# A change to a kernel

A Trainium2 kernel in raw Bass. Each change is traced through the code before it is run; then its result is given, and at the end why.

## The inputs

From the reference program:

~~~python
D_MODEL = 1024
BATCH = 1
SEQ = 256
DEPTH = 2
HEAD_DIM = 64
NSA_HEADS = 8
NSA_GROUPS = 2
NSA_HPG = NSA_HEADS // NSA_GROUPS
CMP_LEN = 32
CMP_STRIDE = 16
CMP_HIDDEN = 256
SEL_BLK = 64
N_SEL = 16
WINDOW = 512
DSA_HEADS = 8
DSA_KV_RANK = 128
IDX_HEADS = 8
IDX_DIM = 64
DSA_TOPK = 256
DIFF_HEADS = 8
DIFF_DIM = 64
D_FF = 4 * D_MODEL
NUM_BUCKETS = 32
MAX_DISTANCE = 128
REL_HEADS = NSA_HEADS + DSA_HEADS
QBLK = 128
N_EVEN = (DEPTH + 1) // 2
N_ODD = DEPTH // 2
ALPHA = (2 * DEPTH) ** 0.25
BETA = (8 * DEPTH) ** -0.25
NEG_INF = -1e30
BIG = 1e9
EPS = 1e-5
NSA_Q = NSA_HEADS * HEAD_DIM
NSA_KV = 2 * NSA_GROUPS * HEAD_DIM
NSA_GATE = NSA_HEADS * 3
DSA_Q = DSA_HEADS * HEAD_DIM
EVEN_SIZES = (NSA_Q, NSA_KV, NSA_KV, NSA_KV, NSA_GATE, DSA_Q, DSA_KV_RANK, IDX_HEADS * IDX_DIM, IDX_DIM, IDX_HEADS)
EVEN_IN = sum(EVEN_SIZES)
EVEN_OUT = NSA_Q + DSA_HEADS * HEAD_DIM
ODD_IN = 3 * DIFF_HEADS * 2 * DIFF_DIM
ODD_OUT = DIFF_HEADS * 2 * DIFF_DIM
DEPTH_2 = 1
CONV_W = 5
def setup_inputs(seed=0):
    out = dict(first_inputs(seed))
    for name, value in second_inputs(seed + 1).items():
        if name != "x":
            out[name + "_2"] = value
    return out
def setup_inputs(seed=0):
    import zlib
    import numpy as np
    out = dict(_drawn_inputs(seed))
    spreads = {}
    factors = {'nsa_pe_k': 19.988,
     'dsa_kv_norm': 8.0,
     'diff_subln': 8.0,
     'dn_out_norm_2': 11.687,
     'q_norm_2': 27.356,
     'k_norm_2': 27.284,
     'norm_mix_post_2': 3.6,
     'norm_mlp_pre_2': 13.642,
     'norm_mlp_post_2': 51.804}
    for name, (base, spread) in spreads.items():
        noise = np.random.default_rng([zlib.crc32(name.encode()), seed]).standard_normal(out[name].shape)
        drawn = base * np.exp(spread * noise) if base else spread * noise
        out[name] = __import__('jax').numpy.asarray(drawn.astype(out[name].dtype))
    for name, factor in factors.items():
        out[name] = (out[name] * factor).astype(out[name].dtype)
    return out
~~~

## The kernel

This version passes the check below. Parts that the changes do not touch are left out, as marked.

~~~python
import math
from contextlib import ExitStack
from functools import partial
import numpy as np
import concourse.bass as bass
from concourse import mybir
F32 = mybir.dt.float32
F32R = mybir.dt.float32r
ALU = mybir.AluOpType
ACT = mybir.ActivationFunctionType
AX_X = mybir.AxisListType.X
ROOTS = "natural_log_exp_and_others"
P = 128
D = 1024
KT = D // P
SEQ = 256
QT = SEQ // P
DFF = 4 * D
META = 16
# ... lines 20 to 29 left out
SCALE = 64 ** -0.5
# ... lines 31 to 57 left out
    at = np.where(dist >= 0, t5_bucket(dist), NUM_BUCKETS)
# ... lines 59 to 92 left out
class Signal:
# ... lines 94 to 104 left out
    def up(self, *name):
        self.counts[self.on] += 1
        if name:
            self.also(*name)
        return self.sems[self.on], 1
    def also(self, *name):
        here = (self.sems[self.on], self.counts[self.on])
        assert self.counting or self.told[name][1] == here[1], name
        self.told[name] = here
    def at(self, *name):
        return self.told.get(name, (None, 1)) if self.counting else self.told[name]
# ... lines 116 to 122 left out
    def up(self, name):
        if name not in self.sems:
            self.sems[name] = self.ctx.enter_context(self.nc.semaphore(f"in_{name}"))
        self.counts[name] = self.counts.get(name, 0) + 1
        return self.sems[name], 16
    def at(self, name, times=1):
        return self.sems.get(name), 16 * times
# ... lines 130 to 136 left out
    def take(self, e, name, signal, *told, hold=False):
        i = self.free.pop(0)
        if self.emptied[i] is not None:
            of, what = self.emptied[i]
            e.wait_ge(*of.at(*what))
        self.emptied[i] = (signal, told)
        self.by_name[name] = i
        if not hold:
            self.free.append(i)
        return self.t[i]
# ... lines 147 to 158 left out
        self.at, self.top = 0, 0
    def take(self, name, *shape, rows=P, dtype=F32, at=None):
        n = int(np.prod(shape))
        if at is None:
            at, self.at = self.at, self.at + -(-n // 8) * 8
        assert self.base + 4 * (at + n) <= self.end, (name, at, n, (self.end - self.base) // 4)
        self.top = max(self.top, at + n)
        t = self.nc.alloc_sbuf_tensor_at(name, [P, n], dtype, offset=self.base + 4 * at)
        a = t[0:rows, :]
        if len(shape) == 2:
            return a.rearrange("p (a b) -> p a b", a=shape[0])
        if len(shape) == 3:
            return a.rearrange("p (a b c) -> p a b c", a=shape[0], b=shape[1])
        return a
# ... lines 173 to 213 left out
        at, n = at_n
        w = w[:, at * n:at * n + n, :]
    return np.ascontiguousarray(w).reshape(P, -1)
def program(nc, I, out):
    ctx = ExitStack()
    with ctx:
        mem = Memory(nc)
        pe, act, vec, pool = (Signal(nc, ctx, n) for n in ("tensor", "scalar", "vector", "gpsimd"))
# ... lines 222 to 227 left out
        eps6 = mem.take("eps6", 1)
# ... lines 229 to 260 left out
        bias = mem.take("bias", 16, SEQ)
# ... lines 262 to 320 left out
        after = late_at + (6 + 2 * LEVELS) * P
        a_log_row, dtb_row = mem.take("a_log_row", 8, at=after), mem.take("dtb_row", 8, at=after + 8)
        qk_norm_row = mem.take("qk_norm_row", 2, 64, at=after + 16)
# ... lines 324 to 445 left out
        def rsqrt(e, dst, src, scale, eps, *told):
            n = src.shape[0]
            e.activation(dst, src, ACT.Ln, bias=eps[0:n, 0:1], scale=scale).then_inc(*act.up())
            e.wait_ge(*act.now())
            e.activation(dst, dst, ACT.Exp, scale=-0.5).then_inc(*act.up(*told))
# ... lines 451 to 663 left out
        def pair_copy(e, dst, name, i0, scale=1.0):
# ... lines 665 to 672 left out
        def ev_scalar(e):
# ... lines 674 to 692 left out
            for t in range(QT):
                e.activation(sq[:, t, :], ps.of(("kv", t))[:, 0:P], ACT.Square, accum_out=stats[:, 0, t:t + 1]).then_inc(
# ... lines 695 to 774 left out
        def ev_vector(e):
# ... lines 776 to 778 left out
            e.memset(eps6, 1e-6).then_inc(*vec.up("ones"))
# ... lines 780 to 864 left out
            e.tensor_reduce(cst[:, 0, :], z, AX_X, ALU.max).then_inc(*vec.up())
# ... lines 866 to 868 left out
            e.tensor_tensor(z, z, cst[:, 0, :].unsqueeze(2).broadcast_to([P, QT * 8, NCMP]), ALU.subtract).then_inc(
                *vec.up("pc_max"))
            e.wait_ge(*act.at("pc"))
            e.tensor_reduce(cst[:, 1, :], z, AX_X, ALU.add).then_inc(*vec.up())
# ... lines 873 to 880 left out
            e.tensor_tensor(z, z, cst[:, 3, :].unsqueeze(2).broadcast_to([P, QT * 8, NCMP]), ALU.mult).then_inc(
# ... lines 882 to 892 left out
        def ev_gpsimd(e):
# ... lines 894 to 913 left out
            e.wait_ge(*landed.at("bias", 2))
            e.tensor_copy(bc[:, 0:8, 0:first], bias[:, 0:8, P + CMP_LEN - 1::CMP_STRIDE]).then_inc(*pool.up())
            e.tensor_copy(bc[:, 8:16, :], bias[:, 0:8, CMP_LEN - 1::CMP_STRIDE][:, :, 0:NCMP]).then_inc(*pool.up("bc"))
# ... lines 917 to 1125 left out
        def attention_scalar(e):
            def turn_copy(u):
                unit_turn_scalar(e, u, slot_free(u, pe, "values"))
            for d in range(8):
# ... lines 1130 to 1138 left out
                if d >= 1:
                    if d < 3:
                        e.wait_ge(*pe.at("product", "dq1", d - 1))
                        e.activation(dqT[:, d + 1, :], ps.of(("dq1", d - 1))[:, 0:SEQ], ACT.Copy, scale=SCALE).then_inc(
# ... lines 1143 to 1184 left out
        def attention_vector(e):
# ... lines 1186 to 1202 left out
            def mask_bias(h):
                if h < 8:
                    if h >= 2:
                        e.wait_ge(*vec.at("z", DSA0 + h - 2))
                    e.tensor_tensor(dbias[:, h % 2, 0:P], bias[:, 8 + h, P:SEQ], taken[:, 0:P], ALU.add).then_inc(
# ... lines 1208 to 1269 left out
        def attention_gpsimd(e):
            def mask_bias(h):
                e.tensor_tensor(dbias[:, h % 2, P:UC], bias[:, 8 + h, :], taken[:, P:UC], ALU.add).then_inc(
# ... lines 1273 to 1307 left out
        def feature_high(e, by, tag, t, i, dst, halves_, at, rows=P):
# ... lines 1309 to 1311 left out
        def feature_low(e, tag, t, i, dst, halves_, at, rows=P):
# ... lines 1313 to 1328 left out
        def norm_scalar(e, tag, c0):
            g, b = mod_cols[:, 0, :], mod_cols[:, 1, :]
            for t in range(QT):
# ... lines 1332 to 1338 left out
                e.activation(n_tok[:, t, 512:D], y_tmp[:, t, 512:D], ACT.Identity, scale=rstd, bias=shift).then_inc(
# ... lines 1340 to 1355 left out
        def add_half(e, tag, t, half, x_ready=None):
# ... lines 1357 to 1364 left out
        def residual_half(e, tag, sub, t, half, x_ready=None):
# ... lines 1366 to 1446 left out
        def mlp_scalar(e, tag, base, tmp, beside={}):
            end = len(WEIGHTS)
            round_weights(e, base + 2)
            for step in range(N_UP + LAG):
                if step < N_UP:
# ... lines 1452 to 1458 left out
                    e.activation(r_, r_, ACT.Square).then_inc(*act.up())
# ... lines 1460 to 1566 left out
        def diff_scalar(e):
            def copy_pair(i, part):
# ... lines 1569 to 1574 left out
                e.activation(dst[:, s:s + 2, :], ps.of(("pair", i, part))[:, :].rearrange("p (a b) -> p a b", a=2),
                             ACT.Copy, scale=SCALE if part == 0 else 1.0).then_inc(*act.up("pair", i, part))
# ... lines 1577 to 1626 left out
        def diff_vector(e):
# ... lines 1628 to 1631 left out
            def pair_norm(i):
                e.wait_ge(*act.at("o_root", i))
                e.tensor_tensor(o_tok[:, i % 2].rearrange("p (a b) -> p a b", a=4),
                                ps.of(("o2", i))[:, :].rearrange("p (a b) -> p a b", a=4),
                                o_st[:, i % 2, 1].unsqueeze(2).broadcast_to([P, 4, P]), ALU.mult).then_inc(
# ... lines 1637 to 1646 left out
            e.tensor_reduce(lam_c[:, 0:2], lam_p.rearrange("p (a d) -> p a d", a=2), AX_X, ALU.add).then_inc(
# ... lines 1648 to 1691 left out
        mem.at = after_cols
# ... lines 1693 to 1703 left out
        kv_tok = mem.take("kv_tok", 3, 2, 512)
        z_tok = mem.take("z_tok", QT, 512)
        aqk_at = mem.at
        aqk = mem.take("aqk", 3, 10, 64)
        assert mem.at <= late_at, (mem.at, late_at)
        BUFS = ("a", "qk", "aT", "qk_last", "x", "xT", "w", "bv", "bek", "kdec", "qdec", "s")
        mem.at = two_at
# ... lines 1711 to 1713 left out
        assert mem.at <= two_at + KT * L2 + D + 12 * (L2 + 4)
# ... lines 1715 to 1720 left out
        meta_bufs = [{**{n: mem.take(f"d{d}_{n}_meta", 4, META, at=early_at[d] + 3 * 512 + i * 64)
                         for i, n in enumerate(("a", "aT", "w"))},
                      "x": mem.take(f"d{d}_x_meta", 8, META, at=early_at[d] + 3 * 512 + 3 * 64),
# ... lines 1724 to 1727 left out
        mem.at = phase_base + 4640
        aT = mem.take("aT", 4, SEQ)
        akT = mem.take("akT", 2, L2)
        rot_at = mem.at
# ... lines 1732 to 1739 stand in the diff
        za = [mem.take(f"za{i}", 2, L2, at=aqk_at + i * 2 * L2) for i in range(2)]
        paT = [mem.take(f"paT{i}", 2, UC, at=(rot_at, aqk_at + 4 * L2)[i]) for i in range(2)]
        ast = [mem.take(f"ast{i}", 2, 4, at=rot_at + 2 * UC + 8 * i) for i in range(2)]
        assert 4 * L2 + 2 * UC <= 3 * 10 * 64 and 2 * QT * 4 * 64 <= 2 * UC + 32 + 480
# ... lines 1744 to 1755 stand in the diff
        post_mlp = mem.take("post_mlp", D)
        st3 = mem.take("st3", QT, 16)
        relu_end = mem.take("relu_end", 2, 512)
        post_mix = mem.take("post_mix", D, at=after + 336)
# ... lines 1760 to 1762 left out
        EVERY = slice(0, L2)
        def rows_of(t):
            return slice(TOK_AT[t], TOK_AT[t] + TT_ROWS[t])
        mix_pre = col("mix_pre", 0, KT)
        def meta_tensor(e):
            features_tensor(e, "b2", 2, meta_n, (act, act), META, act)
        def meta_norm_scalar(e):
            e.wait_ge(*landed.at("late", LATE))
            e.activation(meta_n, meta_x, ACT.Square, accum_out=rms[0:META, 0, 2:3]).then_inc(*act.up())
            e.wait_ge(*act.now())
            rsqrt(e, rms[0:META, 1, 2:3], rms[0:META, 0, 2:3], 1.0 / D, eps6)
            e.wait_ge(*act.now())
            e.activation(meta_n, meta_x, ACT.Copy, scale=rms[0:META, 1, 2:3]).then_inc(*act.up("normed", "b2", 2))
# ... lines 1776 to 1785 left out
        def two_norms_scalar(e):
            for t in range(QT):
# ... lines 1788 to 1792 left out
                e.activation(n_tok[:, t, 0:512], x_tok[:, t, 0:512], ACT.Square, accum_out=sums[:, 0:1]).then_inc(*act.up())
                e.wait_ge(*act.now())
                e.activation(stats[:, t, 20:21], sums[:, 0:1], ACT.Identity, bias=eps6, scale=1.0 / D).then_inc(*act.up())
                e.wait_ge(*vec.at("x", "m1", t, 1))
                e.activation(n_tok[:, t, 512:D], x_tok[:, t, 512:D], ACT.Square, accum_out=sums[:, 1:2]).then_inc(*act.up())
# ... lines 1798 to 1811 left out
        def two_norms_vector(e):
# ... lines 1813 to 1827 left out
            def second_norm(t):
                e.wait_ge(*act.at("rms", t))
                e.tensor_scalar(n_tok[:, t, 512:D], x_tok[:, t, 512:D], rms[:, 1, t:t + 1], None, ALU.mult).then_inc(
# ... lines 1831 to 1867 left out
        def rows_tensor(e, kv):
            for t in (2, 0, 1):
# ... lines 1870 to 1874 left out
                m.then_inc(*pe.up("kv_tok", kv, t))
        def rows_scalar(e, kv):
            for t in (2, 0, 1):
                r = TT_ROWS[t]
                e.wait_ge(*pe.at("kv_tok", kv, t))
                e.activation(kv_tok[0:r, t, kv, :], ps.of(("kv_tok", kv, t))[0:r, :], ACT.Copy).then_inc(
                    *act.up("kv_tok", kv, t))
        def in_tensor(e, axial, ahead):
# ... lines 1883 to 1901 left out
            for t in range(3):
                b = ps.take(e, ("akv", t), act, "akv", t)
                m = token_product3(e, weights(IN2 + 6), CW, w_split, slice(TOK_AT[t], TOK_AT[t] + P), b[:, 0:CW])
                m.then_inc(*pe.up("akv", t))
            pe.also("used", IN2 + 6)
# ... lines 1907 to 1909 left out
            steps_of(ahead, 1)
            rows_product(e, IN2 + 8, "aq1")
            steps_of(ahead, 2)
# ... lines 1913 to 1923 stand in the diff
                e.activation(conv[:, i, 0:L2], ps.of(("sums", i))[:, 0:L2], ACT.Ln, bias=eps6[:, 0:1]).then_inc(*act.up("ln", i))
            grp = slice(4 * g4, 4 * g4 + 4)
            e.wait_ge(*act.now())
            e.activation(conv[:, grp, 0:L2], conv[:, grp, 0:L2], ACT.Exp, scale=-0.5).then_inc(*act.up("rsqrt", g4))
        def in_scalar(e, axial, ahead):
# ... lines 1929 to 1933 left out
            def silu(g4):
                grp = slice(4 * g4, 4 * g4 + 4)
# ... lines 1936 to 1946 left out
            for t in range(3):
                r = TT_ROWS[t]
                b = ps.of(("akv", t))
                e.wait_ge(*pe.at("akv", t))
                e.activation(aqk[0:r, t, 8:10, :], b[0:r, 0:P].rearrange("p (h d) -> p h d", d=64), ACT.Copy).then_inc(*act.up())
                e.activation(av[0:r, t, :], b[0:r, P:CW], ACT.Copy).then_inc(*act.up("akv", t))
# ... lines 1953 to 1960 stand in the diff
            e.wait_ge(*vec.at("g_abs"))
            e.activation(st2[:, :, 16:24], st2[:, :, 16:24], ACT.Exp, scale=-1.0).then_inc(*act.up())
            e.wait_ge(*act.now())
            e.activation(st2[:, :, 16:24], st2[:, :, 16:24], ACT.Ln, bias=ones[:, 0:1]).then_inc(*act.up("g_ln"))
            for half in range(2):
                round_weights(e, IN2 + 9 + half)
                e.wait_ge(*pe.at(f"aq{half}"))
                e.activation(aqk[:, 0:2, 4 * half:4 * half + 4, :],
# ... lines 1969 to 1975 stand in the diff
            for half in range(2):
                e.wait_ge(*pe.at(f"z{half}"))
                e.activation(z_tok[:, :, half * CW:(half + 1) * CW], ps.of(f"z{half}")[:, :].rearrange("p (t n) -> p t n", t=2),
                             ACT.Silu).then_inc(*act.up(f"z{half}"))
# ... lines 1980 to 1995 stand in the diff
                tap = lambda i, j: col("conv", j * 12 + i)
# ... lines 1997 to 2018 left out
                c.then_inc(*(vec.up("ba") if t == 2 else vec.up()))
# ... lines 2020 to 2026 stand in the diff
                if g4 == 0:
# ... lines 2028 to 2035 left out
            e.tensor_tensor(g_, g_, dtb_row.unsqueeze(1).broadcast_to([P, 3, 8]), ALU.add).then_inc(*vec.up())
# ... lines 2037 to 2046 left out
            e.wait_ge(*vec.now())
            e.tensor_tensor(g_, g_, ex_row.unsqueeze(1).broadcast_to([P, 3, 8]), ALU.mult).then_inc(*vec.up("bg"))
# ... lines 2049 to 2054 stand in the diff
            sum_queries_vector(e, 1)
            steps_of(ahead, 1)
            lower_weights(e, OUT2)
        def in_gpsimd(e):
# ... lines 2059 to 2061 left out
            turn_tables_gpsimd(e)
            for g4 in (1, 0):
# ... lines 2064 to 2072 stand in the diff
                decay_gpsimd(e, d, d)
            for d in range(2):
# ... lines 2075 to 2077 left out
        def steps_of(axial, n):
            for _ in range(n):
                next(axial)
# ... lines 2081 to 2083 left out
        def wide(a):
            return a.unsqueeze(1).broadcast_to([a.shape[0], 4, a.shape[1]])
        def by_head(b, C, n=None):
            return b[0:C, :].rearrange("p (h c) -> p h c", h=4)[:, :, 0:C if n is None else n]
        def per_head(c):
            return c.unsqueeze(2).broadcast_to([c.shape[0], 4, P])
        def by_half(b, rows, n, at=0, groups=4):
            return b[rows, at:at + groups * HALF].rearrange("p (g c) -> p g c", g=groups)[:, :, 0:n]
        def halves_of(k, B, C, real, back):
            if not real:
                return (slice(0, C),), None, None, B["x"][0:C], B["w"][0:C, :, 0:C]
# ... lines 2095 to 2099 left out
        before = {(0, 0): (0, 2), (0, 1): (0, 0), (1, 1): (1, 2), (1, 0): (1, 1)}
        def delta_tensor(e, d, t, first):
# ... lines 2102 to 2108 left out
            at = lambda h: slice(h * HALF, h * HALF + N)
            g = ba[0:C, t, 8 + 4 * d:12 + 4 * d]
            four = lambda b: [b[0:C, h * P:h * P + C] for h in range(4)]
            b = ps.take(e, ("gc", k), act, "e_tot_in", k)
# ... lines 2113 to 2119 stand in the diff
            e.matmul(b[0:C, 0:4], M1, g, start=True, stop=True)
            e.matmul(b[:, 4:8], ones[0:C, :], g, start=True, stop=True).then_inc(*pe.up("gc", k))
# ... lines 2122 to 2217 left out
        def delta_scalar(e, d, t, first):
# ... lines 2219 to 2226 left out
            def scaled_rows(name, kv, scale, *told):
                for h in range(4):
                    e.activation(B[name][0:C, h, :], kv_tok[0:C, t, kv, tok(h)], ACT.Copy, scale=scale[0:C, h:h + 1]).then_inc(
# ... lines 2230 to 2236 left out
            e.activation(B["w"][0:C, :, 0:n], gc[0:C].unsqueeze(2).broadcast_to([C, 4, n]), ACT.Copy).then_inc(*act.up("w", k))
# ... lines 2238 to 2256 left out
            for l in range(1, n_levels):
                if l == rows_level:
                    if not first:
                        e.wait_ge(*pe.at("s", (d, 2)))
                    e.wait_ge(*vec.at("bg", k))
                    if real:
                        scaled_rows("bv", 1, beta)
                    else:
                        scaled_rows("bv", 1, beta, "rows", k)
                yield
# ... lines 2267 to 2284 left out
        def delta_vector(e, d, t, first):
# ... lines 2286 to 2339 left out
            for l in range(1, n_levels):
# ... lines 2341 to 2344 left out
                else:
                    e.tensor_tensor(ws, by_half(b, slice(0, C), N), level(l, 1 - back, slice(0, C)), ALU.mult).then_inc(*vec.up("w", k, l))
# ... lines 2347 to 2356 left out
                elif l == n_levels - 1:
                    e.tensor_tensor(xs[:, 4:8, :], xs[:, 4:8, :], by_half(b, slice(0, C), N, 4 * HALF), ALU.subtract).then_inc(
                        *vec.up("xT", k, l))
                elif turns(real, l):
                    e.tensor_tensor(xs[:, 0:4, :], xs[:, 0:4, :], by_half(b, slice(0, C), N), ALU.subtract).then_inc(*vec.up("x", k, l))
                    turn_inverse(l)
                else:
                    e.tensor_tensor(xs, xs, by_half(b, slice(0, C), N, 0, 8), ALU.subtract).then_inc(*vec.up("x", k, l))
# ... lines 2365 to 2382 left out
            if real:
# ... lines 2384 to 2386 left out
                vec.also("s", k)
            else:
# ... lines 2389 to 2395 stand in the diff
                    live.append(ahead if k == (0, 0) else chunks(*k, k[1] == 2 or k[0] == k[1]))
                waiting = [c for c in waiting if c[1] > n]
                steps, done, left = (0 if n == 0 else 2 if n < 5 else 1), 0, []
# ... lines 2399 to 2404 stand in the diff
                live = left
                n += 1
            for _ in axial:
                pass
        AXIAL = [(pair, t) for pair in range(4) for t in range(QT)]
        def axial_tensor(e):
            for step in range(len(AXIAL) + 2):
                u = step - 2
                if u >= 0:
                    pair, t = AXIAL[u]
                    g = pair // 2
                    if t == 0:
                        ps.take(e, ("heads2", pair), vec, "o", "axial", 4 + pair, hold=True)
# ... lines 2418 to 2424 left out
                    if t == 1:
                        pe.also("heads2", pair)
# ... lines 2427 to 2429 left out
                if 0 <= u < len(AXIAL):
                    for i in range(2):
# ... lines 2432 to 2436 left out
                        e.transpose(b[0:META, 2 * P:3 * P], z[:, SEQ:L2], ident).then_inc(*pe.up("aturn", u, i))
                    yield
                u = step
                if u < len(AXIAL):
                    pair, t = AXIAL[u]
# ... lines 2442 to 2447 stand in the diff
                                 start=True, stop=True).then_inc(*pe.up("alogits", u, i))
                    yield
        def axial_scalar(e):
            for step in range(len(AXIAL) + 2):
                u = step - 2
                if u >= 0:
                    if u % 2:
                        head_out_scalar(e, 4 + u // 2, ("heads2", u // 2), "axial")
                    yield
                u = step - 1
                if 0 <= u < len(AXIAL):
                    if u >= 2:
                        e.wait_ge(*pe.at("avalues", u - 2))
                    for i in range(2):
# ... lines 2462 to 2464 left out
                        e.activation(p_[0:META, SEQ:UC], b[0:META, SEQ:UC], ACT.Copy).then_inc(
# ... lines 2466 to 2468 left out
                if u < len(AXIAL):
# ... lines 2470 to 2474 left out
                    for i in range(2):
                        h = 2 * pair + i
                        e.activation(z[:, i, :], ps.of(("alogits", u, i))[:, 0:L2], ACT.Exp, bias=st[:, i, 0:1],
                                     scale=q_len(t, h, 1), accum_out=st[:, i, 1:2]).then_inc(*act.up("ae", u, i))
# ... lines 2479 to 2482 left out
        def turn_keys_tensor(e):
            b = ps.take(e, "akT", act, "akT")
            e.wait_ge(*pool.at("rot_k"))
            for t in range(3):
                r = TT_ROWS[t]
                m = e.transpose(b[:, t * P:t * P + r], rot_k[0:r, t].rearrange("p a b -> p (a b)"), ident[0:r, 0:r])
            m.then_inc(*pe.up("akT"))
        def turn_queries_tensor(e, half):
            b = ps.take(e, ("aT", half), act, "aT", half)
            e.wait_ge(*pool.at("rot", half))
            for i in range(2):
                for t in range(QT):
                    m = e.transpose(b[:, i * SEQ + t * P:i * SEQ + (t + 1) * P],
                                    rot[:, t, 2 * i:2 * i + 2, :].rearrange("p a b -> p (a b)"), ident)
            m.then_inc(*pe.up("aT", half))
        def square_queries_scalar(e, half):
# ... lines 2499 to 2501 left out
            e.activation(sqk, aqk[:, 0:2, 4 * half:4 * half + 4, :], ACT.Square).then_inc(*act.up("query_square", half))
        def copy_keys_scalar(e):
            b = ps.of("akT")
            e.wait_ge(*pe.at("akT"))
            for g in range(2):
                for half in range(2):
                    c = e.activation(akT[HALVES[half], g, :], b[HALVES[g], 0:L2], ACT.Copy)
                    c.then_inc(*(act.up("akT") if g and half else act.up()))
        def copy_queries_scalar(e, half):
# ... lines 2511 to 2524 stand in the diff
            e.wait_ge(*pool.now())
            e.wait_ge(*act.at("w", (d, t)))
            e.memset(buf[d, t]["xT"][HALVES[1 - back], :, HALVES[back]], 0.0).then_inc(*pool.up("blank", (d, t)))
        def decay_gpsimd(e, d, t):
            B = buf[d, t]
            e.wait_ge(*pool.now())
# ... lines 2531 to 2539 stand in the diff
                e.tensor_tensor(split(turn_table[:, :, i, :]), split(rope[:, 0:2, 32 * trig:32 * trig + 32]),
                                row[:, :, s, :].unsqueeze(1).broadcast_to([P, 2, 2, 16]), ALU.mult).then_inc(*pool.up())
            pool.also("tables")
# ... lines 2543 to 2563 stand in the diff
            lo_hi = lambda v: [turned(v)[:, :, :, i, :] for i in range(2)]
            trig = lambda t, i: rope[0:TT_ROWS[t], t, 32 * i:32 * i + 32].rearrange("p (a d) -> p a d", a=2).unsqueeze(1).broadcast_to(
                [TT_ROWS[t], 2, 2, 16])
            tmp = lambda t, i: sqk_k[0:TT_ROWS[t], t, :, 32 * i:32 * i + 32].rearrange("p n (a d) -> p n a d", a=2)
            e.wait_ge(*vec.at("key_sum"))
            e.wait_ge(*pool.at("key_scaled"))
            for t in range(3):
                lo_, hi_ = lo_hi(aqk[0:TT_ROWS[t], t, 8:10, :])
                e.tensor_tensor(tmp(t, 0), hi_, trig(t, 1), ALU.mult).then_inc(*pool.up())
                e.tensor_tensor(tmp(t, 1), lo_, trig(t, 1), ALU.mult).then_inc(*pool.up())
            for t in range(3):
                (lo_, hi_), (o_lo, o_hi) = lo_hi(aqk[0:TT_ROWS[t], t, 8:10, :]), lo_hi(rot_k[0:TT_ROWS[t], t])
                e.tensor_tensor(o_lo, lo_, trig(t, 0), ALU.mult).then_inc(*pool.up())
                e.tensor_tensor(o_hi, hi_, trig(t, 0), ALU.mult).then_inc(*pool.up())
            pool.also("key_cos")
# ... lines 2579 to 2583 left out
            pool.also("rot_k")
        def rotate_queries_gpsimd(e, half):
            hs = slice(4 * half, 4 * half + 4)
            turned = lambda v: v.rearrange("p n (a s d) -> p n a s d", a=2, s=2)
            lo_hi = lambda v: [turned(v)[:, :, :, i, :] for i in range(2)]
            table = lambda t, i: turn_table[:, t, i, :].rearrange("p (a d) -> p a d", a=2).unsqueeze(1).broadcast_to([P, 4, 2, 16])
# ... lines 2590 to 2595 stand in the diff
                e.tensor_tensor(tmp(t, 0), hi_, table(t, 1), ALU.mult).then_inc(*pool.up())
                e.tensor_tensor(tmp(t, 1), lo_, table(t, 3), ALU.mult).then_inc(*pool.up())
            if half:
                e.wait_ge(*pe.at("aT", 0))
            for t in range(QT):
                (lo_, hi_), (o_lo, o_hi) = lo_hi(aqk[:, t, hs, :]), lo_hi(rot[:, t])
                e.tensor_tensor(o_lo, lo_, table(t, 0), ALU.mult).then_inc(*pool.up())
                e.tensor_tensor(o_hi, hi_, table(t, 2), ALU.mult).then_inc(*pool.up())
            pool.also("query_cos", half)
            e.wait_ge(*pool.at("query_cos", half))
            for t in range(QT):
                o_lo, o_hi = lo_hi(rot[:, t])
                e.tensor_tensor(o_lo, o_lo, tmp(t, 0), ALU.subtract).then_inc(*pool.up())
                e.tensor_tensor(o_hi, o_hi, tmp(t, 1), ALU.add).then_inc(*pool.up())
            pool.also("rot", half)
        def axial_vector(e):
            for step in range(len(AXIAL) + 2):
                u = step - 2
                if u >= 0:
                    if u % 2:
                        head_out_vector(e, 4 + u // 2, ("heads2", u // 2), "axial")
# ... lines 2617 to 2621 left out
                if u < len(AXIAL):
                    pair, t = AXIAL[u]
                    st = ast[u % 2]
                    for i in range(2):
# ... lines 2626 to 2633 stand in the diff
                        e.wait_ge(*act.at("ae", u, i))
                        e.reciprocal(st[:, i, 2:3], st[:, i, 1:2]).then_inc(*vec.up("arecip", u, i))
# ... lines 2636 to 2638 left out
        def end_tensor(e):
            out_begin(e, "y2")
            for n, i in enumerate((2, 3)):
                e.wait_ge(*vec.at("o", "axial", 2 * i + 1))
                out_step(e, "y2", OUT2 + n, heads_of(i), n == 0)
# ... lines 2644 to 2651 left out
            out_tail(e, "y2", (OUT2 + 2, OUT2 + 3), (heads_of(0), heads_of(1)))
            for t in range(QT):
                for half in range(2):
                    ps.give(("y2", t, half))
            for t in range(QT):
                keep_running(e, IDLE["y2"][t], "y2", t)
                for i in range(2):
                    b = ps.take(e, ("T", "y2", t, i), END_PUTS[t][i], "h_put", "y2", t, i)
                    e.wait_ge(*vec.at("post", "y2", t, i))
                    for k in range(4):
                        m = e.transpose(b[:, tok(k)], x_tok[:, t, (4 * i + k) * P:(4 * i + k + 1) * P], ident)
                    m.then_inc(*pe.up("T", "y2", t, i))
            keep_running(e, IDLE["y2"][QT], "y2", QT)
            mlp_tensor(e, "m2", MLP2, {}, "y2")
        def dn_group(t):
            return slice(None), slice(0, 4), tok(t)
        def post_norm_scalar(e, tag, t, beside=()):
            st = st3[:, t, :]
            for half in range(2):
# ... lines 2671 to 2681 stand in the diff
            else:
                e.activation(st[:, 3:4], st[:, 3:4], ACT.Exp, scale=-0.5, bias=st[:, 10:11]).then_inc(*act.up("post_root", tag, t))
        def mlp_length_scalar(e):
            for t in range(QT):
                st = st3[:, t, :]
                e.wait_ge(*vec.at("post", "y2", t, 1))
                e.activation(n_end[:, t, :], x_tok[:, t, :], ACT.Square, accum_out=st[:, 8:9]).then_inc(*act.up())
                e.wait_ge(*act.now())
                e.activation(st[:, 9:10], st[:, 8:9], ACT.Ln, bias=eps6[:, 0:1], scale=1.0 / D).then_inc(*act.up())
# ... lines 2691 to 2694 left out
                e.activation(st[:, 11:12], st[:, 11:12], ACT.Copy, scale=1.0 / D).then_inc(*act.up("mlp_length", t))
        def end_scalar(e):
            mlp_pre = col("mlp_pre", 0, KT)
            for t in range(QT):
                e.wait_ge(*vec.at("dn_sum", t))
                rsqrt(e, st2[:, t, 4:8], st2[:, t, 0:4], 1.0 / P, eps6, "dn_root", t)
# ... lines 2701 to 2707 left out
            for t in range(QT):
                post_norm_scalar(e, "y2", t, [partial(feature_puts, e, act, "y2", 0, 0, h_end, 0, mlp_pre, None, P)] if t else ())
            feature_high(e, act, "y2", 0, 0, h_end, x_split, 0)
            feature_puts(e, act, "y2", 0, 1, h_end, 0, mlp_pre, None, P)
            feature_high(e, act, "y2", 0, 1, h_end, x_split, 0)
            for i in range(2):
                feature_high(e, vec, "y2", 1, i, h_end, x_split, P)
# ... lines 2715 to 2718 left out
        def post_norm_vector(e, tag, which, t):
            st = st3[:, t, :]
            e.wait_ge(*landed.at("post", which + 1))
            for half in range(2):
                cs = half_cols(half)
# ... lines 2724 to 2731 stand in the diff
                cs = half_cols(half)
# ... lines 2733 to 2735 left out
        def end_vector(e):
            for t in range(QT):
# ... lines 2738 to 2742 left out
                e.tensor_reduce(s0, osq, AX_X, ALU.add).then_inc(*vec.up("dn_sum", t))
                e.wait_ge(*act.at("dn_root", t))
                e.tensor_tensor(o4, o4, s1.unsqueeze(2).broadcast_to([P, 4, P]), ALU.mult).then_inc(*vec.up())
# ... lines 2746 to 2765 left out
        def tensor(e):
# ... lines 2767 to 2778 left out
            pe.stage("two")
# ... lines 2780 to 2786 stand in the diff
            e.preload_act_table_set(ROOTS)
# ... lines 2788 to 2804 left out
            axial, ahead = axial_scalar(e), delta_scalar(e, 0, 0, True)
# ... lines 2806 to 2812 stand in the diff
        def vector(e):
# ... lines 2814 to 2819 left out
            mlp_vector(e, "m0", MLP0, relu_tmp, BETWEEN0, {13: partial(new_residual, tag="y0", ln_uses=1, t=0), 14: residual_and_modulation})
# ... lines 2821 to 2828 left out
            mlp_vector(e, "m1", MLP1, relu_tmp, BETWEEN1,
                       {**{6 + t: partial(new_residual, tag="y1", ln_uses=3, t=t) for t in range(QT)}, 16: meta_low_vector})
# ... lines 2831 to 2833 left out
            axial, ahead = axial_vector(e), delta_vector(e, 0, 0, True)
# ... lines 2835 to 2859 left out
        def mixer_loads(e):
            e.dma_start(bias, I["bias_by_distance"][:, :, :]).then_inc(*landed.up("bias"))
            e.dma_start(ukT, I["ukT"][:, :, :]).then_inc(*landed.up("bias"))
# ... lines 2863 to 2871 left out
        def late_loads(e):
# ... lines 2873 to 2876 left out
            e.dma_start(qk_norm_row[:, 0, :], I["q_norm_2"][0].partition_broadcast(P)).then_inc(*landed.up("late"))
            e.dma_start(qk_norm_row[:, 1, :], I["k_norm_2"][0].partition_broadcast(P)).then_inc(*landed.up("late"))
# ... lines 2879 to 2967 left out
~~~

## The check

Each version is built for the chip and then run in the instruction-level simulator with its race detector on. The run must end, and the outputs must be finite and agree with the reference within bounds. A version can fail by a data race, a semaphore race, a deadlock, NaN or inf, wrong values, a read of memory that it has not written, or a refusal by the build. The simulator fills memory that was never written with NaN and refuses most reads of bytes that still belong to an earlier tile.

## Change 1, to the kernel above

~~~diff
--- before.py
+++ after.py
@@ -1732,8 +1732,8 @@
         rot = mem.take("rot", QT, 4, 64)
         sqk = mem.take("sqk", QT, 4, 64)
         mem.at = rot_at + 2 * UC + 32 + 480
-        q_sum = mem.take("q_sum", 2, QT, 4)
-        q_scale = mem.take("q_scale", 2, QT, 4)
+        squares = mem.take("squares", 22)
+        roots = mem.take("roots", 22)
         o_acc = mem.take("o_acc", QT, 512)
         dst_ = {(d, t): mem.take(f"d{d}{t}_st", 6, 4) for d in range(2) for t in range(3)}
         assert mem.at <= phase_base + 4640 + 2 * SLOT
@@ -1744,12 +1744,9 @@
         mem.at = late_at + 6 * P + (2 * JOIN + 1) * HALF
         rot_k = mem.take("rot_k", 3, 2, 64)
         sqk_k = mem.take("sqk_k", 3, 2, 64)
-        k_sum = mem.take("k_sum", 3, 2)
-        k_root = mem.take("k_root", 3, 2)
-        eps64 = mem.take("eps64", 1)
         assert mem.at <= after
         turn_table = mem.take("turn_table", QT, 4, 32, at=two_at - 320)
-        q_len = lambda t, h, n: q_scale[:, h // 4, t, h % 4:h % 4 + n]
+        q_len = lambda t, h, n: roots[:, 6 + 8 * (h // 4) + 4 * t + h % 4:6 + 8 * (h // 4) + 4 * t + h % 4 + n]
         mem.at = after_cols
         n_end = mem.take("n_end", QT, D)
         h_end = mem.take("h_end", KT, SEQ)
@@ -1913,11 +1910,10 @@
             rows_product(e, IN2 + 9, "z0")
             rows_tensor(e, 0)
             steps_of(ahead, 1)
-            turn_keys_tensor(e)
             turn_queries_tensor(e, 0)
             rows_product(e, IN2 + 10, "z1")
             rows_tensor(e, 1)
-            turn_queries_tensor(e, 1)
+            turn_keys_tensor(e)
         def norm_logs(e, g4):
             for i in range(4 * g4, 4 * g4 + 4):
                 e.wait_ge(*pe.at("sums", i))
@@ -1953,8 +1949,6 @@
             e.preload_act_table_set(ROOTS)
             norm_logs(e, 1)
             norm_logs(e, 0)
-            e.wait_ge(*vec.at("key_sum"))
-            rsqrt(e, k_root.rearrange("p a b -> p (a b)"), k_sum.rearrange("p a b -> p (a b)"), 1.0 / 64, eps6, "key_root")
             e.activation(ex_row, a_log_row, ACT.Exp).then_inc(*act.up("a_log"))
             e.wait_ge(*vec.at("b_max"))
             e.activation(st2[:, :, 8:16], st2[:, :, 8:16], ACT.Exp, scale=-1.0).then_inc(*act.up("b_exp"))
@@ -1969,7 +1963,9 @@
                              ps.of(f"aq{half}")[:, :].rearrange("p (t h d) -> p t h d", t=2, d=64), ACT.Copy).then_inc(*act.up(f"aq{half}"))
                 if half == 0:
                     square_queries_scalar(e, 0)
+                    square_keys_scalar(e)
                     steps_of(ahead, 1)
+                    roots_scalar(e, 0)
             steps_of(ahead, 2)
             square_queries_scalar(e, 1)
             silu(2)
@@ -1980,16 +1976,9 @@
                 if half == 0:
                     rows_scalar(e, 0)
                     steps_of(ahead, 1)
-                    copy_keys_scalar(e)
                     copy_queries_scalar(e, 0)
                     round_weights(e, OUT2)
             e.preload_act_table_set(ROOTS)
-            rows_scalar(e, 1)
-            e.wait_ge(*vec.at("query_sum", 0))
-            e.wait_ge(*vec.at("query_sum", 1))
-            flat = lambda a: a.rearrange("p h t n -> p (h t n)")
-            rsqrt(e, flat(q_scale), flat(q_sum), 1.0, eps64, "q_scale")
-            copy_queries_scalar(e, 1)
         def in_vector(e, axial, ahead):
             def taps(g4):
                 group = range(4 * g4, 4 * g4 + 4)
@@ -2020,7 +2009,6 @@
             for c in range(IN2 + 6, IN2 + 9):
                 lower_weights(e, c)
             taps(2)
-            sum_keys_vector(e)
             for g4 in (1, 0):
                 grp = slice(4 * g4, 4 * g4 + 4)
                 e.wait_ge(*act.at("rsqrt", g4))
@@ -2049,6 +2037,7 @@
             lower_weights(e, IN2 + 9)
             steps_of(ahead, 1)
             sum_queries_vector(e, 0)
+            sum_keys_vector(e)
             steps_of(ahead, 1)
             lower_weights(e, IN2 + 10)
             steps_of(ahead, 1)
@@ -2064,9 +2053,9 @@
                 e.wait_ge(*act.at("silu", g4))
                 for i in range(4 * g4, 4 * g4 + 4):
                     e.tensor_tensor(conv[:, i, 0:L2], cT[:, i, :], cT[:, i, :], ALU.mult).then_inc(*pool.up("square", i))
+            rotate_queries_gpsimd(e, 0)
             rotate_keys_gpsimd(e)
-            for half in range(2):
-                rotate_queries_gpsimd(e, half)
+            rotate_queries_gpsimd(e, 1)
             for d in range(2):
                 blank_gpsimd(e, d, d)
             for d in range(2):
@@ -2113,7 +2102,6 @@
             e.wait_ge(*vec.at("bg"))
             if t == 2:
                 e.wait_ge(*landed.at("late", LATE))
-                e.wait_ge(*act.at("kv_tok", 1, 1))
                 e.wait_ge(*low_made(IN2 + 10))
             elif not first:
                 e.wait_ge(*low_made(OUT2 + 1))
@@ -2389,7 +2377,7 @@
                 e.tensor_copy(S, by_head(b, P)).then_inc(*vec.up("s", k))
             yield
         CHUNKS = (((0, 2), 0), ((1, 2), 0), ((0, 0), 0), ((1, 1), 0), ((0, 1), 4), ((1, 0), 4))
-        def beside_axial(chunks, axial, ahead):
+        def beside_axial(chunks, axial, ahead, behind_meta=(), behind_first=()):
             live, waiting, n = [], list(CHUNKS), 0
             while live or waiting:
                 for k, start in [c for c in waiting if c[1] == n]:
@@ -2399,6 +2387,8 @@
                 for i, c in enumerate(live):
                     if next(c, "end") != "end":
                         left.append(c)
+                    for work in (behind_meta if (n, i) == (0, 1) else behind_first if (n, i) == (0, 3) else ()):
+                        work()
                     while done * len(live) < steps * (i + 1):
                         next(axial, None)
                         done += 1
@@ -2442,6 +2432,8 @@
                     for i in range(2):
                         ps.take(e, ("alogits", u, i), act, "ae", u, i)
                     if u == 0:
+                        e.wait_ge(*act.at("akT"))
+                    if u == 4:
                         e.wait_ge(*act.at("aT", 1))
                     for i, lo in enumerate(HALVES):
                         e.matmul(ps.of(("alogits", u, i))[:, 0:L2], aT[lo, pair, tok(t)], akT[lo, pair // 2, :],
@@ -2511,14 +2503,24 @@
             e.wait_ge(*pe.at("aT", half))
             e.activation(aT[:, 2 * half:2 * half + 2, :], ps.of(("aT", half))[:, :].rearrange("p (a b) -> p a b", a=2),
                          ACT.Copy).then_inc(*act.up("aT", half))
+        def square_keys_scalar(e):
+            e.activation(sqk_k[:, 0:2], aqk[:, 0:2, 8:10, :], ACT.Square).then_inc(*act.up())
+            e.activation(sqk_k[0:META, 2], aqk[0:META, 2, 8:10, :], ACT.Square).then_inc(*act.up("key_square"))
+        def roots_scalar(e, half):
+            at = slice(14, 22) if half else slice(0, 14)
+            if half:
+                e.wait_ge(*vec.at("query_sum", 1))
+            else:
+                e.wait_ge(*vec.at("key_sum"))
+            rsqrt(e, roots[:, at], squares[:, at], 1.0 / 64, eps6, "roots", half)
         def sum_keys_vector(e):
-            e.wait_ge(*pool.at("key_square"))
-            e.tensor_reduce(k_sum[:, 0:2, :].rearrange("p a b -> p (a b)"), sqk_k[:, 0:2].rearrange("p a b c -> p (a b) c"), AX_X,
-                            ALU.add).then_inc(*vec.up())
-            e.tensor_reduce(k_sum[0:META, 2, :], sqk_k[0:META, 2], AX_X, ALU.add).then_inc(*vec.up("key_sum"))
+            e.wait_ge(*pool.at("blank_sums"))
+            e.wait_ge(*act.at("key_square"))
+            e.tensor_reduce(squares[:, 0:4], sqk_k[:, 0:2].rearrange("p a b c -> p (a b) c"), AX_X, ALU.add).then_inc(*vec.up())
+            e.tensor_reduce(squares[0:META, 4:6], sqk_k[0:META, 2], AX_X, ALU.add).then_inc(*vec.up("key_sum"))
         def sum_queries_vector(e, half):
             e.wait_ge(*act.at("query_square", half))
-            e.tensor_reduce(q_sum[:, half].rearrange("p a b -> p (a b)"), sqk.rearrange("p a b c -> p (a b) c"), AX_X,
+            e.tensor_reduce(squares[:, 6 + 8 * half:14 + 8 * half], sqk.rearrange("p a b c -> p (a b) c"), AX_X,
                             ALU.add).then_inc(*vec.up("query_sum", half))
         def blank_gpsimd(e, d, t):
             back = d
@@ -2531,9 +2533,9 @@
             e.wait_ge(*act.at("qdec", (d, t)))
             e.tensor_tensor(B["qdec"], B["qdec"], cT[:, 0:4, rows_of(t)], ALU.mult).then_inc(*pool.up("qdec", (d, t)))
         def turn_tables_gpsimd(e):
-            e.memset(k_sum, 1.0).then_inc(*pool.up("key_blank"))
-            e.memset(eps64, 64 * 1e-6).then_inc(*pool.up())
             e.wait_ge(*landed.at("late", LATE))
+            e.tensor_scalar(qk_norm_row[:, 0, :], qk_norm_row[:, 0, :], SCALE, None, ALU.mult).then_inc(*pool.up("scaled_row"))
+            e.wait_ge(*pool.at("scaled_row"))
             row = qk_norm_row[:, 0, :].rearrange("p (a s d) -> p a s d", a=2, s=2)
             for i, (trig, s) in enumerate(((0, 0), (1, 1), (0, 1), (1, 0))):
                 split = lambda v: v.rearrange("p t (a d) -> p t a d", a=2)
@@ -2543,21 +2545,17 @@
         def rotate_keys_gpsimd(e):
             both = (slice(0, P), slice(0, 2)), (slice(0, META), slice(2, 3))
             keys = [aqk[r, t, 8:10, :] for r, t in both]
-            e.wait_ge(*act.at("akv", 2))
-            for (r, t), k_ in zip(both, keys):
-                e.tensor_tensor(sqk_k[r, t], k_, k_, ALU.mult).then_inc(*pool.up())
-            pool.also("key_square")
-            e.wait_ge(*pool.at("key_square"))
+            e.wait_ge(*act.at("key_square"))
             for (r, t), k_ in zip(both, keys):
                 n, m = k_.shape[0], k_.shape[1]
                 e.tensor_tensor(k_, k_, qk_norm_row[r, 1:2, :].unsqueeze(1).broadcast_to([n, m, 2, 64]), ALU.mult).then_inc(
                     *pool.up())
             pool.also("key_gained")
-            e.wait_ge(*act.at("key_root"))
+            e.wait_ge(*act.at("roots", 0))
             e.wait_ge(*pool.at("key_gained"))
             for (r, t), k_ in zip(both, keys):
                 n, m = k_.shape[0], k_.shape[1]
-                e.tensor_tensor(k_, k_, k_root[r, t, :].unsqueeze(3).broadcast_to([n, m, 2, 64]), ALU.mult).then_inc(
+                e.tensor_tensor(k_, k_, roots[:, 0:6].rearrange("p (a b) -> p a b", a=3)[r, t, :].unsqueeze(3).broadcast_to([n, m, 2, 64]), ALU.mult).then_inc(
                     *pool.up())
             pool.also("key_scaled")
             turned = lambda v: v.rearrange("p n (a s d) -> p n a s d", a=2, s=2)
@@ -2590,6 +2588,8 @@
             tmp = lambda t, i: sqk[:, t, :, 32 * i:32 * i + 32].rearrange("p n (a d) -> p n a d", a=2)
             e.wait_ge(*pool.at("tables"))
             e.wait_ge(*act.at(f"aq{half}"))
+            if half == 0:
+                e.memset(squares[:, 4:6], 1.0).then_inc(*pool.up("blank_sums"))
             e.wait_ge(*vec.at("query_sum", half))
             for t in range(QT):
                 lo_, hi_ = lo_hi(aqk[:, t, hs, :])
@@ -2626,8 +2626,8 @@
                         e.wait_ge(*pe.at("alogits", u, i))
                         e.tensor_reduce(st[:, i, 0:1], ps.of(("alogits", u, i))[:, 0:L2], AX_X, ALU.max, negate=True).then_inc(*vec.up())
                     e.wait_ge(*vec.now())
-                    if u == 0:
-                        e.wait_ge(*act.at("q_scale"))
+                    if u % 4 == 0:
+                        e.wait_ge(*act.at("roots", u // 4))
                     e.tensor_tensor(st[:, :, 0:1], st[:, :, 0:1], q_len(t, 2 * pair, 2).unsqueeze(2), ALU.mult).then_inc(
                         *vec.up("amax", u))
                     for i in range(2):
@@ -2671,11 +2671,14 @@
                 e.wait_ge(*pe.at("out" if half else "out_half", tag, t))
                 c = e.activation(relu_end[:, half, :], ps.of((tag, t, half))[:, :], ACT.Square, accum_out=st[:, half:half + 1])
                 c.then_inc(*act.up("post_sq", tag, t, half))
+                if half == 0:
+                    scale = 1.0 / D if tag == "y2" else st[:, 11:12]
+                    e.wait_ge(*act.at("post_sq", tag, t, 0))
+                    e.activation(st[:, 2:3], st[:, 0:1], ACT.Identity, bias=eps6[:, 0:1], scale=scale).then_inc(*act.up())
             for work in beside:
                 work()
-            e.wait_ge(*vec.at("post_sum", tag, t))
-            scale = 1.0 / D if tag == "y2" else st[:, 11:12]
-            e.activation(st[:, 3:4], st[:, 2:3], ACT.Ln, bias=eps6[:, 0:1], scale=scale).then_inc(*act.up())
+            e.wait_ge(*act.at("post_sq", tag, t, 1))
+            e.activation(st[:, 3:4], st[:, 1:2], ACT.Ln, bias=st[:, 2:3], scale=scale).then_inc(*act.up())
             e.wait_ge(*act.now())
             if tag == "y2":
                 e.activation(st[:, 3:4], st[:, 3:4], ACT.Exp, scale=-0.5).then_inc(*act.up("post_root", tag, t))
@@ -2724,8 +2727,6 @@
                 e.wait_ge(*act.at("post_sq", tag, t, half))
                 e.tensor_tensor(n_end[:, t, cs], ps.of((tag, t, half))[:, :], post[which][:, cs], ALU.mult).then_inc(
                     *vec.up("gained", tag, t, half))
-            e.tensor_scalar(st[:, 2:3], st[:, 0:1], st[:, 1:2], None, ALU.add).then_inc(*vec.up("post_sum", tag, t))
-            for half in range(2):
                 vec.also("y", tag, t, half)
             e.wait_ge(*act.at("post_root", tag, t))
             for half in range(2):
@@ -2780,7 +2781,7 @@
             axial, ahead = axial_tensor(e), delta_tensor(e, 0, 0, True)
             in_tensor(e, axial, ahead)
             pe.stage("delta")
-            beside_axial(lambda *chunk: delta_tensor(e, *chunk), axial, ahead)
+            beside_axial(lambda *chunk: delta_tensor(e, *chunk), axial, ahead, (), [partial(turn_queries_tensor, e, 1)])
             pe.stage("end")
             end_tensor(e)
         def scalar(e):
@@ -2806,7 +2807,8 @@
             in_scalar(e, axial, ahead)
             e.wait_ge(*act.now())
             act.stage("delta")
-            beside_axial(lambda *chunk: delta_scalar(e, *chunk), axial, ahead)
+            beside_axial(lambda *chunk: delta_scalar(e, *chunk), axial, ahead, [partial(rows_scalar, e, 1)],
+                         [partial(copy_keys_scalar, e), partial(roots_scalar, e, 1), partial(copy_queries_scalar, e, 1)])
             e.wait_ge(*act.now())
             act.stage("end")
             end_scalar(e)
~~~

### Trace

1. Hunks in order.
- Memory: `q_sum`, `q_scale` (16 words each) become `squares`, `roots` (22 words each). `k_sum`, `k_root`, `eps64` go. `q_len` indexes `roots` at 6 + 8*(h//4) + 4t + h%4.
- `in_tensor`: `turn_keys_tensor` moves last, and `turn_queries_tensor(e, 1)` leaves.
- `in_scalar`: the key rsqrt goes. `square_keys_scalar` and `roots_scalar(e, 0)` are added under half 0. `rows_scalar(e, 1)`, the key copy, the second root and the second query copy leave.
- `in_vector`: `sum_keys_vector` follows `sum_queries_vector(e, 0)`.
- `in_gpsimd`: query half 0, then keys, then half 1.
- `delta_tensor`: the wait on `kv_tok` (1, 1) goes for t == 2.
- `beside_axial`: work lists run at (n, i) = (0, 1) and (0, 3).
- `axial_tensor`: u == 0 waits on `akT`, u == 4 on `aT` 1. `axial_vector` waits on `roots` 0 or 1.
- `turn_tables_gpsimd` scales the norm row by SCALE. `blank_sums` is a Pool memset of `squares[:, 4:6]`.
- `post_norm_*`: `post_sum` is replaced by Ln with bias `st[:, 2:3]`, and `y` is told inside the loop.

2. Space. 22 words round to 24, so two tensors take 48 words where 32 stood: growth of 64 bytes per partition, guarded by `assert mem.at <= phase_base + 4640 + 2 * SLOT`. SLOT is not printed, so no total can be formed. The removed key tensors only shrink their region.

3. Who writes `squares[:, 0:14]` before `roots_scalar(e, 0)` reads it? Columns 0:4 come from the first reduce on 128 rows. Columns 4:6 come from the memset on 128 rows, then from the reduce on rows 0:META. Columns 6:14 come from `sum_queries_vector(e, 0)`, at 6 + 8*0 = 6. Vector waits `blank_sums` before the key reduces, and Scalar waits `key_sum`. The Vector counter is higher at `key_sum` than at `query_sum` 0, so both reduces and the memset are covered.

4. Indices. `sqk` flattens (t, head), so half 1, t=1, h=7 gives 6+8+4+3 = 21, the last of 22 columns. For u=0, `q_len(0, 0, 2)` is 6:8. For u=4, pair is 2 and h is 4, giving 14:16, inside the second root slice 14:22. The key view `roots[:, 0:6]` as (3, 2) with `[r, t, :]` and `unsqueeze(3)` fits [n, m, 2, 64].

5. Arithmetic. Before: (sum + 64e-6)^-0.5 = (1/8)(sum/64 + 1e-6)^-0.5. Now `roots` is (sum/64 + 1e-6)^-0.5 and the rotation tables carry SCALE = 1/8. The products agree. The row is scaled once, after the `late` wait, and `scaled_row` is waited before it is read.

6. Does Scalar read `aqk[..., 8:10, :]` while its own akv copies are in flight? Between the copies and `square_keys_scalar` stands the g_abs Exp followed by `e.wait_ge(*act.now())`, which drains the earlier Scalar increments. Pool overwrites the keys only after `key_square`, and writes its `sqk_k` temporaries only after `key_sum`.

7. Cycle around `roots` 0? Pool needs `tables` and `aq0`, does `blank_sums`, then waits `query_sum` 0. Vector runs `lower_weights(e, IN2 + 9)`, one ahead step, then both sums. Scalar has already issued `round_weights(e, IN2 + 9)`, `aq0`, both squares and one ahead step before waiting `key_sum`. `lower_weights(e, IN2 + 10)` comes after the sums. Nothing printed makes Vector need Scalar work behind the root. Pool then finishes half 0 without the keys, and the keys need only `roots` 0. Tensor reaches `turn_keys_tensor` after z1 and `rows_tensor(e, 1)`, neither of which needs it.

8. Deferred work. At n=0 `live` is (0,2), (1,2), (0,0), (1,1), so (0,1) lies after both meta steps and (0,3) after the (1,1) step. `steps` is 0 at n=0, so no axial step precedes them. At u=0 Tensor reads `aT` pair 0, copied by Scalar before its stage barrier, and `akT`, which it now waits for. At u=4 it reads pair 2, guarded by `aT` 1.

9. Overlays. `ast[0]` at rot_at + 2*UC can lie inside `sqk`, which Pool still uses for half 1, while u=0 no longer waits `aT` 1. Tensor itself waited `pool.at("rot", 1)` in `turn_queries_tensor(e, 1)` before the first logits, and Vector waits `alogits` before writing `ast`; Pool is finished by then. Scalar writes `za` over `aqk` after `copy_queries_scalar(e, 1)`, which waits `pe.at("aT", 1)`, later than `rot` 1.

10. PSUM ring. Banks of kv_tok 1 are emptied only at (0,1), and the akT bank at (0,3). Could Tensor need one earlier than Scalar can free it? `free.pop(0)` is oldest first. With eight banks and no holds, after `akT` the four oldest belong to z1, `aT` 0 and earlier work; three kv_tok banks come next, then akT. A cycle needs five takes in the two meta first steps, or eight before `aT` 1. `("gc", k)` is the only printed take there; lines 2122 to 2217 are left out. It stays open.

11. `kv_tok` values: Scalar now writes them at (0,1) and reads them in `scaled_rows("bv", 1, beta)` later. The old stage wait on `act.now()` no longer covers this. The meta chunks run several steps between; the ahead chunk has four printed steps done and takes its fifth just after. Whether that is `rows_level` or holds a Scalar wait is in left-out lines. The removed Tensor wait protected no printed Tensor read of `kv_tok`.

12. `post_norm_scalar`: `st[:, 2:3]` is issued between post_sq 0 and post_sq 1, so waiting on post_sq 1 covers it. Ln(scale*st1 + (scale*st0 + eps)) equals the old value. In tag m2, `st[:, 11:12]` is made in `mlp_length_scalar`, long before. An Identity with pointer scale and bias is a legal ACTIVATE by the Trainium skill's "ScalarE: Activation LUTs".

13. `post_norm_vector`: `post_root` used to follow `post_sum`, which followed both gained writes of `n_end`. Now `post_root` implies nothing of these Vector writes, and the Trainium skill's VectorE page says its DRAIN does not make a same-engine read-after-write safe. The consumer is in lines 2733 to 2735, left out. The name `gained` is told per half, which fits a wait there, but none is visible. For `y`, the bank is read by Scalar before `post_sq` and by Vector at `gained`, so telling it there is sound.

14. Weighing. No printed line fails. The open places are the self-order on `n_end`, the self-order on `kv_tok` values, and the bank ring. The first two would give a race, the last a deadlock. The riskiest new access whose guard is printed is the `ast[0]` write over `sqk`, closed by `e.wait_ge(*pool.at("rot", half))` ahead of the logits on Tensor. The forecast is a pass, with a race as the main alternative.

Verdict before the run: it passes the check (chance of passing: 64 in 100).

### Result

The version failed with a data race.

~~~text
RaceCondition: Single-core race (core 0)
READ(kv_tok_145) without proper synchronization with prior op WRITE(kv_tok_145) which is Activation instruction #648, but this READ is only synchronized with Activation instructions through #643.
Prior Instruction I-9526 : ACT Activation wait:S[tensor_two]>=45 out=[dt.float32@kv_tok_145_set+512:[[3072, 128], [1, 512]]] in=[dt.float32@bank6_set:[[512, 128], [1, 512]], 0, 1, 0] func=ActivationFunctionType.Copy  update:S[scalar_delta]++1
Current Instruction I-9530 : ACT Activation wait:S[vector_two]>=85 out=[dt.float32@d0_bv_155_set:[[512, 128], [1, 128]]] in=[dt.float32@kv_tok_145_set+512:[[3072, 128], [1, 128]], 0, dt.float32@ba_139_set:[[48, 128], [1, 1]], 0] func=ActivationFunctionType.Copy  update:S[scalar_delta]++1
  Fi
~~~

## Trying a fix

Step 11: activation #648 writes `kv_tok` token tile 0, value half, in `rows_scalar(e, 1)`; the `d0_bv` read in `scaled_rows("bv", 1, beta)` is ordered only through #643. A Scalar self-wait serves every chunk. Step 13's `n_end` lost its printed ordering likewise. The message is cut after "Fi".

~~~diff
--- before.py
+++ after.py
@@ -2248,4 +2248,5 @@
                         e.wait_ge(*pe.at("s", (d, 2)))
                     e.wait_ge(*vec.at("bg", k))
+                    e.wait_ge(*act.at("kv_tok", 1, t))
                     if real:
                         scaled_rows("bv", 1, beta)
@@ -2729,4 +2730,5 @@
                     *vec.up("gained", tag, t, half))
                 vec.also("y", tag, t, half)
+            e.wait_ge(*vec.at("gained", tag, t, 1))
             e.wait_ge(*act.at("post_root", tag, t))
             for half in range(2):
~~~

The `kv_tok` wait makes each value copy land before `bv` reads it, in meta and full chunks alike. It would block Scalar only if a chunk reached `rows_level` before the deferred copies, and the failing order shows chunk (0, 0) after them. The `gained` wait covers both halves of `n_end` and may repeat a left-out wait. No space or count changes. The bank ring of step 10 remains the main risk, so a pass is likelier than not. Chance of passing: 80 in 100.

The patched version passed the check.

The run confirms the patched version, which was not run on a chip. The `kv_tok` wait cures the fault and keeps the deferred copies. The `gained` wait was not tested alone: it guesses at a reader of `n_end` in left-out lines and may be more order than needed, so the pass does not prove it. The printed lines show no other place to mend.

## Why change 1 failed

The deciding rule is the message's: issue order on the Scalar engine does not by itself show that the earlier instruction has completed. Before the change, `e.wait_ge(*act.now())` after `in_scalar` covered these lines. The Trainium skill's VectorE page reports stale adjacent reads, on DVE and ScalarE, for other operands, and in DVE tests one intervening op removed them. Here the t = 1 copy stands between, so harm on a chip is unclear.

The trace in hindsight. Step 11 went wrong. It reached the right buffer and reader, noted that "The old stage wait on `act.now()` no longer covers this", and then said that whether a Scalar wait exists "is in left-out lines". The block at `if l == rows_level:` is printed: it holds `e.wait_ge(*vec.at("bg", k))` and goes straight to `scaled_rows`, with no wait on the copy. The step also placed the chunk correctly: the 1 + 2 + 1 printed `steps_of(ahead, ...)` calls make its next step the fifth. A removed guard with none printed at the reader should have weighed as the finding. The value of `rows_level` is unprinted, but that bears on when the block runs, not on whether it holds a wait. Step 14's "No printed line fails" is wrong for the same reason.

Steps 10 and 13 left two further doubts. The patched version leaves the bank ring of step 10 as it was and shows no deadlock. It adds a `gained` wait at step 13's place, so its pass does not tell whether `n_end` was already guarded in left-out lines.

To carry over. When a producer is moved past an `act.now()` wait into interleaved generators, find every reader that now follows it on that engine, and require before each read an explicit drain or a wait that covers the producer's increment, whether by its own name, by a later count or through another engine that waited for it, even though both instructions are on the Scalar engine.
